# A change to a kernel

A Trainium2 kernel in raw Bass. Each change is traced through the code before it is run; then its result is given, and at the end why.

## The inputs

From the reference program:

~~~python
D_MODEL = 1024
BATCH = 1
SEQ = 256
DEPTH = 1
CHUNK = 64
Q_BLOCK = 128
RMS_EPS = 1e-6
ROPE_THETA = 10000.0
MAX_STREAM_OFFSET_CHUNKS = 512
DA_HEADS = 8
DA_HEAD_DIM = 64
DA_QK_WIDTH = DA_HEADS * 2 * DA_HEAD_DIM
DA_V_DIM = 2 * DA_HEAD_DIM
DA_V_WIDTH = DA_HEADS * DA_V_DIM
MLA_HEADS = 8
MLA_Q_RANK = 384
MLA_KV_RANK = 256
MLA_NOPE_DIM = 128
MLA_ROPE_DIM = 64
MLA_V_DIM = 128
MLA_QK_DIM = MLA_NOPE_DIM + MLA_ROPE_DIM
MLA_V_WIDTH = MLA_HEADS * MLA_V_DIM
IN_SPLITS = (DA_QK_WIDTH, DA_QK_WIDTH, DA_V_WIDTH, MLA_Q_RANK, MLA_KV_RANK, MLA_ROPE_DIM,
             D_MODEL, D_MODEL)
IN_COLS = sum(IN_SPLITS)
D_FF = ((8 * D_MODEL // 3 + 255) // 256) * 256
RET_HEADS = 8
RET_QK_DIM = 64
RET_V_DIM = 128
DSA_HEADS = 8
DSA_HEAD_DIM = 64
DSA_KV_LATENT = 128
IDX_HEADS = 8
IDX_DIM = 64
IDX_TOPK = 256
N_BUCKETS = 32
MAX_DISTANCE = 128
N_GROUPS = 4
EXPERTS_PER_GROUP = 4
N_EXPERTS = N_GROUPS * EXPERTS_PER_GROUP
EXPERT_FF = 256
EXPERT_TOPK = 2
MOE_BLOCK = 4096
def setup_inputs(seed=0):
    out = dict(first_inputs(seed))
    for name, value in second_inputs(seed + 1).items():
        if name != "x":
            out[name + "_2"] = value
    return out
def setup_inputs(seed=0):
    import zlib
    import numpy as np
    out = dict(_drawn_inputs(seed))
    spreads = {}
    factors = {'q_a_norm': 6.802,
     'kv_a_norm': 4.676,
     'b_ada_2': 8.0,
     'norm_mix_g_2': 5.597,
     'ret_gn_g_2': 8.0,
     'dsa_kv_norm_g_2': 8.0,
     'rel_bias_2': 6.849,
     'b_gate_2': 8.0,
     'norm_ffn_g_2': 5.275,
     'b_group_router_2': 8.0,
     'b_expert_router_2': 8.0}
    for name, (base, spread) in spreads.items():
        noise = np.random.default_rng([zlib.crc32(name.encode()), seed]).standard_normal(out[name].shape)
        drawn = base * np.exp(spread * noise) if base else spread * noise
        out[name] = __import__('jax').numpy.asarray(drawn.astype(out[name].dtype))
    for name, factor in factors.items():
        out[name] = (out[name] * factor).astype(out[name].dtype)
    return out
~~~

## The kernel

This version passes the check below. Parts that the changes do not touch are left out, as marked.

~~~python
from contextlib import ExitStack
import numpy as np
import concourse.bass as bass
from concourse import mybir
F32 = mybir.dt.float32
F32R = mybir.dt.float32r
I32 = mybir.dt.int32
ALU = mybir.AluOpType
ACT = mybir.ActivationFunctionType
AX = mybir.AxisListType
P = 128
D = 1024
S = 256
NT = S // P
DK = D // P
CHUNK = 64
HEADS = 8
W = 512
UK = 2
UW = UK * W
NSLOT = 4
# ... lines 22 to 35 left out
N_EXP = 16
GROUPS, PER_GROUP = 4, 4
# ... lines 38 to 44 left out
SC_W = P + S
# ... lines 46 to 69 left out
def shape_constants():
# ... lines 71 to 80 left out
    half = np.arange(32, dtype=np.float32)
# ... lines 82 to 118 left out
    for name, nk, engine in order:
# ... lines 120 to 130 left out
def plan_turns():
# ... lines 132 to 176 left out
    for number, (name, engine) in enumerate(order):
        count[engine] += 1
        turns[name] = (number, engine, count[engine])
        names.append(name)
    return turns, names
BLOCKS, BLOCK_NAMES, N_UNITS = plan_blocks()
# ... lines 183 to 190 stand in the diff
def gate_up_unit(p):
# ... lines 192 to 224 stand in the diff
    def __call__(self, instruction):
        self.mark(instruction)
# ... lines 227 to 230 left out
    def wait(self):
        self.engine.wait_ge(self.done, self.n)
def two_blocks(nc, ins, consts, one_hot_d, small_d, lambda_d, router_d, rel_rows, out):
    ctx = ExitStack()
    with ctx:
# ... lines 236 to 243 left out
        def sem(name):
            return ctx.enter_context(nc.semaphore(name))
# ... lines 246 to 249 left out
        a_hi = sb("a_hi", [P, DK, S], F32R)
        a_lo = sb("a_lo", [P, DK, S], F32R)
        b_hi = sb("b_hi", [P, 5, S], F32R)
        b_lo = sb("b_lo", [P, 5, S], F32R)
# ... lines 254 to 260 left out
        mix = sb("mix", [P, SC_W])
# ... lines 262 to 264 left out
        router_hi = sb("router_hi", [P, DK, 20], F32R)
        router_lo = sb("router_lo", [P, DK, 20], F32R)
# ... lines 267 to 273 left out
        bases = sb("bases", [P, 4], I32)
# ... lines 275 to 283 left out
        sco = psum("sco", [P, 2, W])
        ident = cst[:, C_ID:C_ID + P]
# ... lines 286 to 291 left out
        xn, _ = carve(0, NT, D)
# ... lines 293 to 311 left out
        n_small = len(SMALL)
        SP_W = n_small * P
        xn_lo, xn_hi = (arena_r[:, 2 * a * D:2 * (a + 1) * D].rearrange("p (t n) -> p t n", t=NT) for a in range(2))
        y_hi, y_lo = (arena_r[:, (2 + a) * D:(3 + a) * D] for a in range(2))
# ... lines 316 to 322 left out
        gates_p, slot_gate = arena[:, 5296:5328], arena[:, 5328:5344]
        y_slots = [lin[:, 1, :], turn[:, 1, :]]
# ... lines 325 to 336 left out
        def hi_tiles(u, n=1):
# ... lines 338 to 344 stand in the diff
        hid, _ = carve(4608, NT, EW)
        y_bank = [[lin[:, 2, :], lin[:, 3, :]], [sco[:, 0, :], sco[:, 1, :]]]
        cols = {}
        for name, n in (("neg_half", 4), ("ms", 4), ("lam", 12), ("pos", 2), ("nmax", 8), ("rsum", 8), ("rinv", 8),
                        ("best", 8), ("bn", 12), ("route", 32), ("gates", 32), ("half_r", 2)):
            at = sum(cols[c][1] for c in cols)
# ... lines 351 to 357 left out
        for name, width, eps, n, tokens in JOBS:
# ... lines 359 to 379 left out
        used = sem("units_used")
        evac = {"act": sem("blocks_evacuated_by_act"), "dve": sem("blocks_evacuated_by_dve")}
        turned = sem("turn_bank_filled")
        freed = {"act": sem("turn_bank_freed_by_act"), "dve": sem("turn_bank_freed_by_dve")}
# ... lines 384 to 414 left out
        xn_ready = sem("normalised_rows_ready")
# ... lines 416 to 438 left out
        route_in = sem("router_exponents_wanted")
# ... lines 440 to 446 stand in the diff
        placed = sem("places_of_tokens_ready")
        rows_hi_ready = sem("rows_of_tokens_hi_ready")
        rows_lo_ready = sem("rows_of_tokens_lo_ready")
        gates_ready = sem("gates_in_order_ready")
        side_filled = sem("spare_bank_filled")
        side_hi = sem("spare_bank_hi_ready")
# ... lines 453 to 458 stand in the diff
        pool_step = sem("pool_step")
# ... lines 460 to 486 left out
        def _(sp):
# ... lines 488 to 504 left out
            def load_slice(u, e, down, shift=0):
                if not down:
                    for half in range(2):
                        for w in ("w_ffn_gate", "w_ffn_up"):
                            free_slot(u, shift)
                            src = k_tiles(w)[:, 4 * half:4 * half + 4, bass.ds(e * EW, EW)]
                            sp.dma_start(raw[:, u % NSLOT, :].rearrange("p (k n) -> p k n", k=4), src)\
                              .then_inc(landed[u % NSLOT], 16)
                            u += 1
                else:
                    for k in range(2):
                        free_slot(u, shift)
                        src = ins["w_ffn_down"][0, bass.ds(e * EW + k * P, P), :]
                        sp.dma_start(raw[:, u % NSLOT, :], src).then_inc(landed[u % NSLOT], 16)
# ... lines 519 to 534 left out
            def free_raw(u):
# ... lines 536 to 542 stand in the diff
            def load_gate_up(p, e):
                u = gate_up_unit(p)
                for half in range(2):
                    for w in ("w_exp_gate_2", "w_exp_up_2"):
                        free_raw(u)
                        src = ins[w][0, bass.ds(e, 1)].rearrange("e (k p) n -> p (e k) n", p=P)
                        sp.dma_start(raw_tiles(u)[:, 0, :].rearrange("p (k n) -> p k n", k=4),
                                     src[:, 4 * half:4 * half + 4, :]).then_inc(landed[RAW_AT[u][0]], 16)
                        u += 1
            def load_down(p, e):
                u = down_unit(p)
                for k in range(2):
                    free_raw(u)
                    src = ins["w_exp_down_2"][0, bass.ds(e, 1)].rearrange("e f n -> (e f) n")
                    sp.dma_start(raw_tiles(u)[:, 0, :], src[k * P:(k + 1) * P, :]).then_inc(landed[RAW_AT[u][0]], 16)
# ... lines 558 to 580 stand in the diff
            sp.dma_start(x[:, 1, :], ins["x"][0, P:S, :]).then_inc(x_in[1], 16)
            load("in0", parts=(1, 2, 3))
            load("in1")
            with sp.Fori(1, 3) as i:
                for j in range(2):
                    load("in0", i * (2 * W) + j * W, i * 8, BLOCKS["in0"][1] + 4 * j, True)
            def load_early(n):
                if n == 0:
                    sp.wait_ge(rows_used, 1)
                if n == 1:
                    sp.wait_ge(roped_qk, 1)
                if n >= 3:
                    sp.wait_ge(ada_done, n - 2)
# ... lines 594 to 602 left out
            sp.dma_start(rows[:, 1, :], row_source("ln_mix_post")).then_inc(rows_in[1], 16)
# ... lines 604 to 640 left out
        def _(pool):
# ... lines 642 to 663 left out
            def norm_job(name):
                number, at, width, eps, n, n_act, n_dve, tokens = jobs[name]
# ... lines 666 to 706 left out
            def ada_early(n):
                k, half = n % DK, n // DK
# ... lines 709 to 762 left out
            pool.wait_ge(copied, HEADS)
# ... lines 764 to 770 stand in the diff
                                       hi_tiles(u)[:, 0, :].bitcast(F32), ALU.subtract).then_inc(lo_pool, 1)
            norm_jobs("fin.0", "fin.1")
        @block.scalar
        def _(act):
            split_at = [0]
# ... lines 776 to 782 stand in the diff
                    return
                s = u % NSLOT
                act.wait_ge(landed[s], 16 * (u // NSLOT + 1) + shift * 4)
                if u >= NSLOT or looped:
                    act.wait_ge(used, u - NSLOT + 1 + shift)
                act.activation(w_hi[:, s, :], raw[:, s, :], ACT.Copy).then_inc(hi_ready, 1)
            def split_to(n):
                while split_at[0] < min(n, N_UNITS):
                    split(split_at[0])
                    split_at[0] += 1
# ... lines 793 to 1117 left out
            split_to(u_next)
            act.wait_ge(x_ready, 2 * NT + 1)
# ... lines 1120 to 1149 stand in the diff
                for name in SIDE.get((p, step), ()):
                    act.wait_ge(side_filled, SIDE_ORDER.index(name) + 1)
                    if name.startswith("gather"):
                        act.activation(xc_hi[:, int(name[6:]), :], turn[:, 1, 0:SP_W], ACT.Copy).then_inc(side_hi, 1)
                    elif name.startswith("spread"):
                        c = slice(int(name[6:]) * P, (int(name[6:]) + 1) * P)
                        act.activation(spread[:, :, c], turn[:, 1, 0:SP_W].rearrange("p (q n) -> p q n", q=n_small),
                                       ACT.Copy).then_inc(side_free, 1)
# ... lines 1158 to 1188 stand in the diff
        @block.vector
        def _(dve):
            split_at = [0]
# ... lines 1192 to 1198 stand in the diff
                                          hi_tiles(u)[:, 0, :].bitcast(F32), ALU.subtract).then_inc(lo_ready, 1)
                    return
                s = u % NSLOT
                dve.wait_ge(hi_ready, u + 1 + shift)
                dve.tensor_tensor(w_lo[:, s, :], raw[:, s, :], w_hi[:, s, :].bitcast(F32), ALU.subtract)\
                   .then_inc(lo_ready, 1)
            def split_to(n):
                while split_at[0] < min(n, N_UNITS):
                    split(split_at[0])
                    split_at[0] += 1
# ... lines 1209 to 1216 left out
            def evacuate(name):
                number, u0, units, _, _ = BLOCKS[name]
                dve.wait_ge(used, u0 + units)
# ... lines 1220 to 1230 left out
                elif kind in ("pa", "ro"):
                    gate = gate1 if kind == "pa" else gate2
# ... lines 1233 to 1238 left out
                elif kind in ("pb", "do"):
                    gate = gate1 if kind == "pb" else gate2
# ... lines 1241 to 1701 left out
            dve.wait_ge(freed["act"], TURNS["ad9"][2])
# ... lines 1703 to 1707 left out
            dve.wait_ge(evac["dve"], BLOCKS["xo0"][4])
            dve.wait_ge(first_rows, 5)
            for t in range(NT):
                if t == 1:
# ... lines 1712 to 1714 left out
                    dve.wait_ge(used, u_next)
# ... lines 1716 to 1718 left out
                modulated("v", t, mod[:, 3 * D:4 * D])
# ... lines 1720 to 1725 stand in the diff
                return bass.AP(v.tensor, v.offset, [v.ap[0], v.ap[1], [0, n]])
# ... lines 1727 to 1731 left out
            dve.wait_ge(routed, 2)
# ... lines 1733 to 1742 left out
            dve.tensor_tensor(per(route_x, 4), gl, over(top, 4), ALU.subtract).then_inc(route_in, 1)
# ... lines 1744 to 1756 left out
            dve.wait_ge(routed, 3)
# ... lines 1758 to 1766 left out
            dve.tensor_copy(bases[:, :], choice[:, 0:4]).then_inc(bases_ready, 1)
            first_of(per(r_oh, 16), cst[:, C_W16:C_W16 + 16], 16, m)
            step(dve.scalar_tensor_tensor(out=r_em, in0=r_oh, scalar=2 * NEG, in1=r_em, op0=ALU.mult, op1=ALU.add))
            step(dve.tensor_reduce(v2, per(r_em, 16), AX.X, ALU.max))
# ... lines 1771 to 1777 stand in the diff
            step.mark(dve.tensor_scalar(w1, route_y, 1.0, None, ALU.add))
# ... lines 1779 to 1782 left out
            step.mark(dve.tensor_tensor(per(r_oh, 16), per(r_oh, 16), over(w1, 16), ALU.mult))
# ... lines 1784 to 1809 stand in the diff
                for name in SIDE.get((p, step_name), ()):
                    if name.startswith("gather"):
                        k = int(name[6:])
                        dve.wait_ge(side_hi, k + 1)
                        dve.tensor_tensor(xc_lo[:, k, :], turn[:, 1, 0:SP_W], xc_hi[:, k, :].bitcast(F32),
                                          ALU.subtract).then_inc(side_free, 1)
            expert_hidden(0)
            dve.tensor_copy(member[:, 8:16], sco[:, 1, 68:76]).then_inc(dve_step, 1)
# ... lines 1818 to 1823 left out
            step(dve.tensor_tensor(sel, sel, bass.AP(is_large.tensor, is_large.offset,
                                                     [is_large.ap[0], [0, 2 * NT], [1, n_small]]), ALU.mult))
            step(dve.tensor_tensor(sel, sel, by_row[:, :, 1:4], ALU.add))
            expert_lo(0)
            for t in range(NT):
                for q in range(n_small):
# ... lines 1830 to 1835 stand in the diff
                n = terms[0][2]
                out = gate_out[:, :, first:first + n]
                for a, (at, scalar, _) in enumerate(terms):
# ... lines 1839 to 1847 left out
            by_choice_of(5, [(5, pick(7), 3), (1, pick(4), 3)])
# ... lines 1849 to 1883 stand in the diff
                weighted(t, y_bank[t], mod[:, 5 * D:6 * D])
                step.wait()
                dve.tensor_tensor(x[:, t, :], x[:, t, :], xn[:, t, :], ALU.add).then_inc(x_ready, 1)
            dve.wait_ge(x_ready, 4 * NT)
            dve.wait_ge(rows_in[1], 32)
            for t in range(NT):
                wait_norm(f"fin.{t}")
                dve.scalar_tensor_tensor(out=xn[:, t, :], in0=x[:, t, :], scalar=rstd("fin", t), in1=rows[:, 1, :],
                                         op0=ALU.mult, op1=ALU.mult).then_inc(xn_ready, 1)
        @block.tensor
        def _(pe):
            turn_at = [0]
            unit_at = [0]
            def three(dst, l_hi, l_lo, r_hi, r_lo, start, stop):
                pe.matmul(dst, l_hi, r_hi, start=start, stop=False)
                pe.matmul(dst, l_hi, r_lo, start=False, stop=False)
                return pe.matmul(dst, l_lo, r_hi, start=False, stop=stop)
            def bank_free(name):
                number = BLOCKS[name][0]
                if number >= 2:
                    before = BLOCKS[BLOCK_NAMES[number - 2]]
                    pe.wait_ge(evac[before[3]], before[4])
# ... lines 1906 to 1910 left out
            def product_unit(name, part, shift=0, first=None, tokens=(0, 1)):
# ... lines 1912 to 1918 left out
                wh = w_hi[:, u % NSLOT, :].rearrange("p (k n) -> p k n", k=UK)
                wl = w_lo[:, u % NSLOT, :].rearrange("p (k n) -> p k n", k=UK)
                for k in range(min(UK, nk_all - part * UK)):
                    kt = part * UK + k
# ... lines 1923 to 1956 left out
            def block_loop(first, pairs, label, rows_count):
                number, u0, units, engine, count = BLOCKS[first]
# ... lines 1959 to 1969 left out
            def turn_bank(name):
# ... lines 1971 to 1973 left out
                if number >= 2:
                    _, engine, count = TURNS[TURN_NAMES[number - 2]]
# ... lines 1976 to 1997 left out
            def pairs_freed(name):
                _, engine, count = TURNS[name]
                pe.wait_ge(freed[engine], count)
# ... lines 2001 to 2110 left out
            def mlp(name, label, n, rows_label, count):
# ... lines 2112 to 2141 left out
                def last_down(e, u):
                    pe.wait_ge(freed["dve"], freed0 + e)
                    pe.wait_ge(lo_ready, u + 2)
                    for t in range(NT):
                        c = slice(t * P, (t + 1) * P)
                        for k in range(2):
                            s = (u + k) % NSLOT
                            for n_ in range(2):
                                wc = slice(n_ * W, (n_ + 1) * W)
                                i = three(y_bank[t][n_], b_hi[:, k, c], b_lo[:, k, c], w_hi[:, s, wc], w_lo[:, s, wc],
                                          False, k == 1)
                            if t == 1:
                                i.then_inc(used, 1)
                        if t == 0:
                            i.then_inc(first_rows, 1)
# ... lines 2157 to 2163 left out
                def down(e, u, first=False, shift=0, shift_e=0):
                    pe.wait_ge(freed["dve"], freed0 + e + shift_e)
                    for k in range(2):
                        pe.wait_ge(lo_ready, u + k + 1 + shift)
                        s = (u + k) % NSLOT
                        for n_ in range(2):
                            wc = slice(n_ * W, (n_ + 1) * W)
# ... lines 2171 to 2256 left out
            for i in range(HEADS + 2):
# ... lines 2258 to 2260 left out
                if i < HEADS:
# ... lines 2262 to 2264 left out
                    scores(sco[:, i % 2, :], idq_t[r, 4 + i // 2, :], idk_t[r, S:2 * S]).then_inc(scored, 1)
# ... lines 2266 to 2271 left out
                if i >= 2:
                    h = i - 2
                    pe.wait_ge(freed["act"], TURNS[f"dsp{h}"][2])
                    weigh(f"dso{h}", probs_t[:, h % 2, :], [dv[:, t, :] for t in range(NT)], 64)
            pe.wait_ge(freed["dve"], TURNS["dso7"][2])
# ... lines 2277 to 2281 left out
            block_by_rows("xo0", "mh", 3 * NT + 1, gate2, merged)
            block_by_rows("xo1")
# ... lines 2284 to 2302 stand in the diff
                    first, second = member[:, 0:GROUPS], member[:, GROUPS:2 * GROUPS]
                    pe.matmul(sco[:, 1, 64:68], every, first, start=True, stop=False)
                    pe.matmul(sco[:, 1, 64:68], every, second, start=False, stop=True)
                    pe.matmul(sco[:, 1, 68:72], before, first, start=True, stop=True)
                    pe.matmul(sco[:, 1, 72:76], every, first, start=True, stop=False)
                    pe.matmul(sco[:, 1, 72:76], before, second, start=False, stop=True).then_inc(routed, 1)
            def units_ready(u, n):
                for engine, ready in (("dve", lo_ready), ("pool", lo_pool)):
                    counts = [LO_BY[v][1] for v in range(u, u + n) if LO_BY[v][0] == engine]
                    if counts:
                        pe.wait_ge(ready, max(counts))
            def gate_up_products(t, hi, lo, u, half, k):
                kt = 4 * half + k
                rh, rl = (v[:, :, k * EW:(k + 1) * EW] for v in (hi_tiles(u + 2 * half, 2), lo_tiles(u + 2 * half, 2)))
                return three(lin[:, t, :].rearrange("p (a n) -> p a n", a=2), hi, lo, rh, rl, kt == 0, kt == DK - 1)
            def expert_first():
# ... lines 2319 to 2324 stand in the diff
                        for k in range(4):
# ... lines 2326 to 2331 stand in the diff
                            i.then_inc(used, 2)
            def side(p, step):
                for name in SIDE.get((p, step), ()):
                    n = SIDE_ORDER.index(name)
                    if n:
                        pe.wait_ge(side_free, n)
                    b = turn[:, 1, :]
                    if name.startswith("gather"):
                        k = int(name[6:])
# ... lines 2341 to 2346 stand in the diff
                            i = pe.matmul(b[:, 0:SP_W], xn_lo[:, t, c], to, start=False, stop=t == NT - 1)
                    elif name.startswith("spread"):
                        t = int(name[6:])
                        for q in range(n_small):
# ... lines 2351 to 2358 stand in the diff
                            for t in range(NT):
                                g = gates_p[:, N_EXP * t + members[0]:N_EXP * t + members[-1] + 1]
                                i = pe.matmul(b[:, c], place[:, t, q * P:(q + 1) * P].bitcast(F32), g, start=t == 0,
                                              stop=t == NT - 1)
# ... lines 2363 to 2387 stand in the diff
                        i = pe.transpose(turn[:, 0, at:at + P], hid[:, t, k * P:(k + 1) * P], ident)
# ... lines 2389 to 2437 stand in the diff
            "w_gate_2", "b_gate_2", "w_o_2", "norm_ffn_g_2", "w_exp_gate_2", "w_exp_up_2", "w_exp_down_2",
# ... lines 2439 to 2465 left out
~~~

## The check

Each version is built for the chip and then run in the instruction-level simulator with its race detector on. The run must end, and the outputs must be finite and agree with the reference within bounds. A version can fail by a data race, a semaphore race, a deadlock, NaN or inf, wrong values, a read of memory that it has not written, or a refusal by the build. The simulator fills memory that was never written with NaN and refuses most reads of bytes that still belong to an earlier tile.

## Change 1, to the kernel above

~~~diff
--- before.py
+++ after.py
@@ -183,8 +183,8 @@
 TURNS, TURN_NAMES = plan_turns()
 DENSE = 5
 SMALL = [range(5, 8), range(8, 12), range(12, 16)]
+WORK = [0, 1, 2, *SMALL[0], *SMALL[1], 3, *SMALL[2], 4]
 U_MOE = BLOCKS["MOE"][1]
-U_RING = U_MOE + 6
 AHEAD = 6
 N_RAW = 12
 N_HI = 2 * NSLOT
@@ -192,33 +192,41 @@
     return U_MOE + (0, 6)[p] if p < 2 else U_MOE + 10 + 6 * (p - 2)
 def down_unit(p):
     return U_MOE + 4 if p == 0 else N_UNITS - 2 if p == N_EXP - 1 else gate_up_unit(p + 1) + 4
+def dense(p):
+    return WORK[p] < DENSE
 def small_group(p):
-    return next(q for q, members in enumerate(SMALL) if p in members)
+    return next((q for q, members in enumerate(SMALL) if WORK[p] in members), None)
+def opens_group(p):
+    return not dense(p) and WORK[p] == SMALL[small_group(p)][0]
+def closes_group(p):
+    return not dense(p) and WORK[p] == SMALL[small_group(p)][-1]
+def follows_group(p):
+    return p < N_EXP and dense(p) and p > 0 and closes_group(p - 1)
 def plan_slots():
-    ring_raw = [4, 5, 6, 7, 8, 9, 10, 11, 2, 3, 0, 1]
-    ring_hi = [2, 3, 6, 7, 0, 1, 4, 5]
+    by_pool = [u for q in range(N_EXP) if not dense(q) for u in (gate_up_unit(q) + 1, down_unit(q))]
     raw_at, hi_at, lo_by = [], [], []
     raw_last, raw_count, hi_last = {}, {}, {}
     count = {"dve": 0, "pool": 0}
     for u in range(N_UNITS):
-        ring = u >= U_RING
-        r = ring_raw[(u - U_RING) % N_RAW] if ring else u % NSLOT
-        h = ring_hi[(u - U_RING) % N_HI] if ring else u % NSLOT
+        ring = u >= U_MOE
+        r = (u - U_MOE) % N_RAW if ring else u % NSLOT
+        h = (u - U_MOE) % N_HI if ring else u % NSLOT
         raw_count[r] = raw_count.get(r, 0) + 1
         raw_at.append((r, raw_count[r], raw_last.get(r)))
         hi_at.append((h, hi_last.get(h)))
         raw_last[r] = hi_last[h] = u
         if not ring:
             hi_last[NSLOT + h] = u
-        engine = "pool" if u >= gate_up_unit(DENSE) and (u - U_RING) % 3 == 1 else "dve"
+        engine = "pool" if u in by_pool else "dve"
         count[engine] += 1
         lo_by.append((engine, count[engine]))
     return raw_at, hi_at, lo_by
 RAW_AT, HI_AT, LO_BY = plan_slots()
-SIDE = {(0, "down"): ["slot_gates", "gather0"], (0, "mid"): ["gather1"], (0, "gate_up"): ["gather2"],
-        (1, "mid"): ["gather3"], (1, "gate_up"): ["gather4"], (1, "down"): ["gather5"],
-        (2, "mid"): ["gather6"], (2, "gate_up"): ["gather7"], (2, "down"): ["spread0"], (3, "mid"): ["spread1"]}
-SIDE_ORDER = ["slot_gates"] + [f"gather{k}" for k in range(DK)] + ["spread0", "spread1"]
+SIDE = {(0, "down"): ["gather0"], (0, 1): ["gather1"], (0, 3): ["gather2"], (0, 5): ["gather3"],
+        (0, "gate_up"): ["gather4"], (1, 1): ["gather5"], (1, 3): ["gather6"], (1, 5): ["gather7"],
+        (1, "gate_up"): ["spread0"], (1, "down"): ["spread1", "slot_gates"]}
+SIDE_ORDER = [f"gather{k}" for k in range(DK)] + ["spread0", "spread1", "slot_gates"]
+assert SIDE_ORDER == [name for names in SIDE.values() for name in names]
 class Counted:
     def __init__(self, engine, done):
         self.engine, self.done, self.n = engine, done, 0
@@ -338,7 +346,7 @@
             h = HI_AT[u][0]
             return (w_hi if h < NSLOT else w_lo)[:, h % NSLOT:h % NSLOT + n, :]
         def lo_tiles(u, n=1):
-            if u < U_RING:
+            if u < U_MOE:
                 return w_lo[:, u % NSLOT:u % NSLOT + n, :]
             return slots(u, n, raw_r, rows_r, mod_r, arena_r[:, 11776:13824].rearrange("p (s n) -> p s n", s=2))
         act_s, _ = carve(4096, NT, EW)
@@ -440,7 +448,6 @@
         route_e = sem("router_exponentials_ready")
         first_rows = sem("sums_of_first_token_block")
         routed = sem("router_logits_ready")
-        routed_out = sem("router_logits_out")
         extra_in = sem("expert_constants_landed")
         grouped = sem("group_choice_ready")
         bases_ready = sem("first_experts_ready")
@@ -453,6 +460,7 @@
         side_free = sem("spare_bank_freed")
         slots_hi = sem("slot_sums_hi_ready")
         slots_lo = sem("slot_sums_lo_ready")
+        slots_done = sem("slot_sums_ready")
         y_done = sem("expert_sums_ready")
         dve_step = sem("dve_step")
         act_step = sem("act_step")
@@ -536,7 +544,7 @@
                 before = RAW_AT[u][2]
                 if before is None:
                     return
-                if before < U_RING:
+                if before < U_MOE:
                     sp.wait_ge(lo_ready, LO_BY[before][1])
                 else:
                     sp.wait_ge(used, before + 1)
@@ -558,23 +566,26 @@
                     u += 1
             def load_experts():
                 load_gate_up(0, 0)
+                sp.wait_ge(evac["dve"], BLOCKS["gt3"][4])
                 load_down(0, 0)
-                sp.wait_ge(evac["dve"], BLOCKS["gt3"][4])
                 sp.wait_ge(scored, 3 * HEADS)
                 sp.wait_ge(used, BLOCKS["xo1"][1])
                 sp.wait_ge(xn_ready, 4 * NT)
                 sp.wait_ge(bases_ready, 1)
                 why = "a first expert is one of a few constants"
-                base = [nc.values_load(bases[0:1, a:a + 1], [mybir.EngineType.SP], min_val=1, max_val=12,
-                                       skip_runtime_bounds_check_because=why) for a in range(4)]
-                experts = [0] + [base[0] + j for j in range(DENSE - 1)]
-                for q, members in enumerate(SMALL):
-                    experts += [base[1 + q] + j for j in range(len(members))]
-                load_gate_up(1, experts[1])
+                first = {}
+                def expert(p):
+                    q = small_group(p)
+                    a = 0 if q is None else 1 + q
+                    if a not in first:
+                        first[a] = nc.values_load(bases[0:1, a:a + 1], [mybir.EngineType.SP], min_val=1, max_val=12,
+                                                  skip_runtime_bounds_check_because=why)
+                    return first[a] + (WORK[p] - (1 if q is None else SMALL[q][0]))
+                load_gate_up(1, expert(1))
                 for p in range(1, N_EXP):
                     if p + 1 < N_EXP:
-                        load_gate_up(p + 1, experts[p + 1])
-                    load_down(p, experts[p])
+                        load_gate_up(p + 1, expert(p + 1))
+                    load_down(p, expert(p))
             sp.dma_start(x[:, 0, :], ins["x"][0, 0:P, :]).then_inc(x_in[0], 16)
             sp.dma_start(rows[:, 0, :], row_source("ln_mix_pre")).then_inc(rows_in[0], 16)
             load("in0", parts=(0,))
@@ -764,7 +775,7 @@
             pool.wait_ge(turned, TURNS["dsp7"][0] + 1)
             pool.dma_start(extra[:, 0:X_END], consts[:, C_END:C_END + X_END]).then_inc(extra_in, 16)
             norm_jobs("v.0", "v.1")
-            for u in range(U_RING, N_UNITS):
+            for u in range(U_MOE, N_UNITS):
                 if LO_BY[u][0] == "pool":
                     pool.wait_ge(hi_ready, u + 1)
                     pool.tensor_tensor(lo_tiles(u)[:, 0, :], raw_tiles(u)[:, 0, :],
@@ -776,7 +787,7 @@
             unit_at = [0]
             sq_at = [0]
             def split(u, shift=0, looped=False):
-                if u >= U_RING:
+                if u >= U_MOE:
                     act.wait_ge(landed[RAW_AT[u][0]], 16 * RAW_AT[u][1])
                     act.wait_ge(used, HI_AT[u][1] + 1)
                     act.activation(hi_tiles(u)[:, 0, :], raw_tiles(u)[:, 0, :], ACT.Copy).then_inc(hi_ready, 1)
@@ -1120,30 +1131,27 @@
             squares("v.0", [x[:, 0, :]])
             split_to(u_next + LEAD)
             rows_hi("v", 0)
-            split_to(u_next + 4)
+            split_to(u_next + 6)
+            act.wait_ge(xn_ready, 3 * NT + 1)
+            act.activation(xn_hi[:, 0, :], xn[:, 0, :], ACT.Copy).then_inc(rows_hi_ready, 1)
             act.wait_ge(x_ready, 2 * NT + 2)
             squares("v.1", [x[:, 1, :]])
             unit_at[0] = u_next
             rows_hi("v", 1)
             act.wait_ge(xn_ready, 4 * NT)
-            for t in range(NT):
-                act.activation(xn_hi[:, t, :], xn[:, t, :], ACT.Copy).then_inc(rows_hi_ready, 1)
-            act.wait_ge(routed, 1)
-            act.activation(mix[0:20, 0:S], sco[0:20, 0, 0:S], ACT.Copy).then_inc(routed_out, 1)
+            act.activation(xn_hi[:, 1, :], xn[:, 1, :], ACT.Copy).then_inc(rows_hi_ready, 1)
             act.wait_ge(route_in, 1)
             act.activation(route_x, route_x, ACT.Exp).then_inc(route_e, 1)
-            split_to(U_MOE + 5)
             act.wait_ge(route_in, 2)
             act.activation(route_y, route_y, ACT.Exp).then_inc(route_e, 1)
             act.activation(st("route", 30, 1), st("neg_half", 0, 1), ACT.Silu)
-            split_to(U_MOE + 6)
             def expert_silu(p):
                 act.wait_ge(used, gate_up_unit(p) + 4)
-                for t in range(NT if p < DENSE else 1):
+                for t in range(NT if dense(p) else 1):
                     act.activation(act_s[:, t, :], lin[:, t, 0:EW], ACT.Silu).then_inc(silud, 1)
             def expert_hi(p):
                 act.wait_ge(turned, TURNS[f"moe{p}"][0] + 1)
-                n = S if p < DENSE else P
+                n = S if dense(p) else P
                 act.activation(b_hi[:, 0:2, 0:n], turn[:, 0, 0:2 * n].rearrange("p (k n) -> p k n", k=2), ACT.Copy)\
                    .then_inc(turn_hi, 1)
             def side(p, step):
@@ -1158,31 +1166,42 @@
                     else:
                         act.activation(slot_gate[:, 0:N_EXP - DENSE], turn[:, 1, 0:N_EXP - DENSE], ACT.Copy)\
                            .then_inc(side_free, 1)
+            def slot_sums_hi(p):
+                if follows_group(p + 1):
+                    act.wait_ge(slots_done, sum(follows_group(a) for a in range(p + 2)))
+                else:
+                    act.wait_ge(used, down_unit(p) + 2)
+                for n in range(2):
+                    act.activation(y_hi[:, n * W:(n + 1) * W], y_slots[n], ACT.Copy).then_inc(slots_hi, 1)
+            u = gate_up_unit(1)
             expert_silu(0)
             expert_hi(0)
-            split_to(U_RING + 2)
+            split_to(u + 2)
             side(0, "down")
-            split_to(U_RING + AHEAD)
-            side(0, "mid")
-            split_to(U_RING + AHEAD + 2)
+            split_to(u + 4)
+            for kt in (1, 3, 5):
+                split_to(u + AHEAD - 1 + kt // 2)
+                side(0, kt)
+            split_to(u + AHEAD + 2)
             expert_silu(1)
             side(0, "gate_up")
-            split_to(U_RING + AHEAD + 4)
+            split_to(u + AHEAD + 4)
             for p in range(1, N_EXP):
                 u = gate_up_unit(p + 1) + AHEAD
                 expert_hi(p)
-                split_to(u + 2)
-                side(p, "mid")
+                for kt in (1, 3, 5):
+                    split_to(u + 1 + kt // 2)
+                    side(p, kt)
+                    if kt == 3 and closes_group(p) and follows_group(p + 1):
+                        slot_sums_hi(p)
                 split_to(u + 4)
                 if p + 1 < N_EXP:
                     expert_silu(p + 1)
                 side(p, "gate_up")
                 split_to(u + 6)
                 side(p, "down")
-                if p >= DENSE and p == SMALL[small_group(p)][-1]:
-                    act.wait_ge(used, down_unit(p) + 2)
-                    for n in range(2):
-                        act.activation(y_hi[:, n * W:(n + 1) * W], y_slots[n], ACT.Copy).then_inc(slots_hi, 1)
+                if closes_group(p) and not follows_group(p + 1):
+                    slot_sums_hi(p)
             for t in range(NT):
                 act.wait_ge(x_ready, 3 * NT + t + 1)
                 squares(f"fin.{t}", [x[:, t, :]])
@@ -1192,7 +1211,7 @@
             unit_at = [0]
             step = Counted(dve, dve_step)
             def split(u, shift=0):
-                if u >= U_RING:
+                if u >= U_MOE:
                     if LO_BY[u][0] == "dve":
                         dve.wait_ge(hi_ready, u + 1)
                         dve.tensor_tensor(lo_tiles(u)[:, 0, :], raw_tiles(u)[:, 0, :],
@@ -1720,6 +1739,11 @@
             unit_at[0] = u_next
             dve.nop().then_inc(evac["dve"], 1)
             rows_lo("v", 1)
+            split_to(u_next + 6)
+            for t in range(NT):
+                dve.wait_ge(rows_hi_ready, t + 1)
+                dve.tensor_tensor(xn_lo[:, t, :], xn[:, t, :], xn_hi[:, t, :].bitcast(F32), ALU.subtract)\
+                   .then_inc(rows_lo_ready, 1)
             def per(v, n):
                 return v.rearrange("p (t n) -> p t n", t=NT)
             def over(v, n):
@@ -1771,7 +1795,6 @@
             step(dve.tensor_tensor(per(r_em, 16), per(r_em, 16), over(v2, 16), ALU.is_equal))
             dve.tensor_tensor(route_y, v2, v1, ALU.subtract).then_inc(route_in, 1)
             first_of(per(r_em, 16), cst[:, C_W16:C_W16 + 16], 16, m)
-            split_to(U_MOE + 5)
             dve.wait_ge(route_e, 2)
             total, w1 = st("route", 10, 2), st("route", 12, 2)
             step.mark(dve.tensor_reduce(total, per(route_x, 4), AX.X, ALU.add))
@@ -1784,26 +1807,25 @@
             step.mark(dve.tensor_tensor(per(r_em, 16), per(r_em, 16), over(route_y, 16), ALU.mult))
             step.wait()
             step(dve.tensor_tensor(st("gates"), r_oh, r_em, ALU.add))
-            split_to(U_MOE + 6)
             silus = [2 * N_FFN]
             def expert_hidden(p):
-                tokens = NT if p < DENSE else 1
+                tokens = NT if dense(p) else 1
                 silus[0] += tokens
                 dve.wait_ge(silud, silus[0])
                 for t in range(tokens):
                     if p == 0:
                         gate = st("gates", N_EXP * t, 1)
-                    elif p < DENSE:
-                        gate = gates_p[:, N_EXP * t + p:N_EXP * t + p + 1]
+                    elif dense(p):
+                        gate = gates_p[:, N_EXP * t + WORK[p]:N_EXP * t + WORK[p] + 1]
                     else:
-                        gate = slot_gate[:, p - DENSE:p - DENSE + 1]
+                        gate = slot_gate[:, WORK[p] - DENSE:WORK[p] - DENSE + 1]
                     i = dve.scalar_tensor_tensor(out=hid[:, t, :], in0=act_s[:, t, :], scalar=gate,
                                                  in1=lin[:, t, EW:2 * EW], op0=ALU.mult, op1=ALU.mult)
                 i.then_inc(hid_ready, 1)
             def expert_lo(p):
                 turn_pairs[0] += 1
                 dve.wait_ge(turn_hi, turn_pairs[0])
-                n = S if p < DENSE else P
+                n = S if dense(p) else P
                 dve.tensor_tensor(b_lo[:, 0:2, 0:n], turn[:, 0, 0:2 * n].rearrange("p (k n) -> p k n", k=2),
                                   b_hi[:, 0:2, 0:n].bitcast(F32), ALU.subtract).then_inc(freed["dve"], 1)
             def side(p, step_name):
@@ -1830,6 +1852,8 @@
                     i = dve.tensor_scalar(place[:, t, q * P:(q + 1) * P], extra[:, X_COUNT:X_COUNT + P],
                                           sel[:, NT + t, q:q + 1], sel[:, t, q:q + 1], ALU.is_equal, ALU.mult)
             i.then_inc(placed, 1)
+            u = gate_up_unit(1)
+            split_to(u + 4)
             gate_in = per(st("gates"), N_EXP)
             gate_out = per(gates_p, N_EXP)
             def by_choice_of(first, terms):
@@ -1849,35 +1873,36 @@
             by_choice_of(8, [(8, pick(8), 4), (4, pick(5), 4)])
             by_choice_of(12, [(12, pick(9), 4), (8, pick(6), 4)])
             dve.nop().then_inc(gates_ready, 1)
-            dve.wait_ge(rows_hi_ready, NT)
-            for t in range(NT):
-                dve.tensor_tensor(xn_lo[:, t, :], xn[:, t, :], xn_hi[:, t, :].bitcast(F32), ALU.subtract)\
-                   .then_inc(rows_lo_ready, 1)
-            split_to(U_RING + 2)
+            def slot_sums_lo(p):
+                q = small_group(p)
+                for n in range(2):
+                    dve.wait_ge(slots_hi, 2 * q + n + 1)
+                    dve.tensor_tensor(y_lo[:, n * W:(n + 1) * W], y_slots[n],
+                                      y_hi[:, n * W:(n + 1) * W].bitcast(F32), ALU.subtract).then_inc(slots_lo, 1)
             side(0, "down")
-            split_to(U_RING + AHEAD)
-            side(0, "mid")
-            split_to(U_RING + AHEAD + 2)
+            for kt in (1, 3, 5):
+                split_to(u + AHEAD - 1 + kt // 2)
+                side(0, kt)
+            split_to(u + AHEAD + 2)
             expert_hidden(1)
             side(0, "gate_up")
-            split_to(U_RING + AHEAD + 4)
+            split_to(u + AHEAD + 4)
             for p in range(1, N_EXP):
                 u = gate_up_unit(p + 1) + AHEAD
                 expert_lo(p)
-                split_to(u + 2)
-                side(p, "mid")
+                for kt in (1, 3, 5):
+                    split_to(u + 1 + kt // 2)
+                    side(p, kt)
+                    if kt == 3 and closes_group(p) and follows_group(p + 1):
+                        slot_sums_lo(p)
                 split_to(u + 4)
                 if p + 1 < N_EXP:
                     expert_hidden(p + 1)
                 side(p, "gate_up")
                 split_to(u + 6)
                 side(p, "down")
-                if p >= DENSE and p == SMALL[small_group(p)][-1]:
-                    q = small_group(p)
-                    for n in range(2):
-                        dve.wait_ge(slots_hi, 2 * q + n + 1)
-                        dve.tensor_tensor(y_lo[:, n * W:(n + 1) * W], y_slots[n],
-                                          y_hi[:, n * W:(n + 1) * W].bitcast(F32), ALU.subtract).then_inc(slots_lo, 1)
+                if closes_group(p) and not follows_group(p + 1):
+                    slot_sums_lo(p)
             dve.wait_ge(freed["act"], TURNS["ad11"][2])
             for t in range(NT):
                 dve.wait_ge(y_done, t + 1)
@@ -2284,19 +2309,13 @@
             turn_first("v", 3 * NT + 1)
             pe.wait_ge(route_lo, 1)
             pe.wait_ge(copied, HEADS)
+            def route_block(t):
+                for k in range(DK):
+                    m = three(sco[:, 1, 20 * t:20 * t + 20], a_hi[:, k, t * P:(t + 1) * P], a_lo[:, k, t * P:(t + 1) * P],
+                              router_hi[:, k, :], router_lo[:, k, :], k == 0, k == DK - 1)
+                m.then_inc(routed, 1)
             def route(t, kt):
-                if (t, kt) == (0, DK - 1):
-                    pairs_freed("v.3")
-                    for k in range(DK):
-                        m = three(sco[0:20, 0, 0:S], router_hi[:, k, :], router_lo[:, k, :], a_hi[:, k, :],
-                                  a_lo[:, k, :], k == 0, k == DK - 1)
-                    m.then_inc(routed, 1)
-                if (t, kt) == (1, 1):
-                    pe.wait_ge(routed_out, 1)
-                    for b in range(NT):
-                        m = pe.transpose(sco[:, 1, b * 20:b * 20 + 20], mix[0:20, b * P:(b + 1) * P], ident[0:20, 0:20])
-                    m.then_inc(routed, 1)
-                if (t, kt) == (1, 5):
+                if (t, kt) == (1, 3):
                     pe.wait_ge(extra_in, 16)
                     pe.wait_ge(grouped, 1)
                     every, before = ones[:, :].broadcast_to([P, P]), extra[:, X_BEFORE:X_BEFORE + P]
@@ -2319,6 +2338,9 @@
                 u = gate_up_unit(0)
                 for t in range(NT):
                     c = slice(t * P, (t + 1) * P)
+                    if t == 1:
+                        pairs_freed("v.3")
+                        route_block(1)
                     for half in range(2):
                         pairs_freed(f"v.{2 * t + half}")
                         units_ready(u + 2 * half, 2)
@@ -2326,6 +2348,7 @@
                             kt = 4 * half + k
                             i = gate_up_products(t, a_hi[:, kt, c], a_lo[:, kt, c], u, half, k)
                             if (t, kt) == (0, 5):
+                                route_block(0)
                                 turn_second("v", 3 * NT + 1)
                             route(t, kt)
                         if t == 1:
@@ -2341,6 +2364,7 @@
                         c = slice(k * P, (k + 1) * P)
                         if k == 0:
                             pe.wait_ge(rows_lo_ready, NT)
+                            pe.wait_ge(placed, 1)
                         for t in range(NT):
                             to = place[:, t, :]
                             pe.matmul(b[:, 0:SP_W], xn_hi[:, t, c], to, start=t == 0, stop=False)
@@ -2351,8 +2375,6 @@
                             c = slice(q * P, (q + 1) * P)
                             i = pe.transpose(b[:, c], place[:, t, c].bitcast(F32), ident)
                     else:
-                        pairs_freed("v.3")
-                        pe.wait_ge(placed, 1)
                         pe.wait_ge(gates_ready, 1)
                         for q, members in enumerate(SMALL):
                             c = slice(members[0] - DENSE, members[-1] + 1 - DENSE)
@@ -2363,25 +2385,40 @@
                     i.then_inc(side_filled, 1)
             def expert_gate_up(p):
                 u = gate_up_unit(p)
+                q = small_group(p)
                 for half in range(2):
                     units_ready(u + 2 * half, 2)
                     for k in range(4):
                         kt = 4 * half + k
-                        if p < DENSE:
+                        if q is None:
                             for t in range(NT):
                                 c = slice(t * P, (t + 1) * P)
                                 i = gate_up_products(t, a_hi[:, kt, c], a_lo[:, kt, c], u, half, k)
                         else:
-                            q = small_group(p)
                             c = slice(q * P, (q + 1) * P)
                             i = gate_up_products(0, xc_hi[:, kt, c], xc_lo[:, kt, c], u, half, k)
-                    i.then_inc(used, 2)
-                    if half == 0:
-                        side(p - 1, "mid")
+                        if kt == 3 or kt == 7:
+                            i.then_inc(used, 2)
+                        side(p - 1, kt)
                 side(p - 1, "gate_up")
+            def gate_up_after_group(p):
+                u = gate_up_unit(p)
+                for t in range(NT):
+                    c = slice(t * P, (t + 1) * P)
+                    if t == 1:
+                        pe.wait_ge(slots_lo, 2 * small_group(p - 1) + 2)
+                    for half in range(2):
+                        units_ready(u + 2 * half, 2)
+                        if (t, half) == (0, 1):
+                            expert_down(p - 1)
+                        for k in range(4):
+                            kt = 4 * half + k
+                            i = gate_up_products(t, a_hi[:, kt, c], a_lo[:, kt, c], u, half, k)
+                        if t == 1:
+                            i.then_inc(used, 2 + 2 * half)
             def expert_turn(p):
                 pe.wait_ge(hid_ready, N_FFN + p + 1)
-                tokens = NT if p < DENSE else 1
+                tokens = NT if dense(p) else 1
                 for k in range(2):
                     for t in range(tokens):
                         at = (k * tokens + t) * P
@@ -2389,49 +2426,68 @@
                 i.then_inc(turned, 1)
             def expert_down(p):
                 u = down_unit(p)
+                q = small_group(p)
                 pe.wait_ge(freed["dve"], TURNS[f"moe{p}"][2])
                 for k in range(2):
                     units_ready(u + k, 1)
                     wh, wl = hi_tiles(u + k)[:, 0, :], lo_tiles(u + k)[:, 0, :]
                     for n in range(2):
                         wc = slice(n * W, (n + 1) * W)
-                        if p < DENSE:
+                        if q is None:
                             for t in range(NT):
                                 c = slice(t * P, (t + 1) * P)
                                 i = three(y_bank[t][n], b_hi[:, k, c], b_lo[:, k, c], wh[:, wc], wl[:, wc],
                                           p == 0 and k == 0, False)
                         else:
-                            members = SMALL[small_group(p)]
                             i = three(y_slots[n], b_hi[:, k, 0:P], b_lo[:, k, 0:P], wh[:, wc], wl[:, wc],
-                                      p == members[0] and k == 0, p == members[-1] and k == 1)
-                    i.then_inc(used, 1)
+                                      opens_group(p) and k == 0, closes_group(p) and k == 1)
+                    if not follows_group(p + 1):
+                        i.then_inc(used, 1)
+                    elif k == 1:
+                        i.then_inc(slots_done, 1)
+            def last_down(p):
+                u = down_unit(p)
+                pe.wait_ge(freed["dve"], TURNS[f"moe{p}"][2])
+                units_ready(u, 2)
+                for t in range(NT):
+                    c = slice(t * P, (t + 1) * P)
+                    for k in range(2):
+                        wh, wl = hi_tiles(u + k)[:, 0, :], lo_tiles(u + k)[:, 0, :]
+                        for n in range(2):
+                            wc = slice(n * W, (n + 1) * W)
+                            i = three(y_bank[t][n], b_hi[:, k, c], b_lo[:, k, c], wh[:, wc], wl[:, wc], False, k == 1)
+                    i.then_inc(y_done, 1)
             def spread_sums(q):
-                last = q == n_small - 1
                 for n in range(2):
                     pe.wait_ge(slots_lo, 2 * q + n + 1)
                     for t in range(NT):
                         to = spread[:, q, t * P:(t + 1) * P]
                         pe.matmul(y_bank[t][n], to, y_hi[:, n * W:(n + 1) * W], start=False, stop=False)
-                        i = pe.matmul(y_bank[t][n], to, y_lo[:, n * W:(n + 1) * W], start=False, stop=last)
-                        if last and n == 1:
-                            i.then_inc(y_done, 1)
+                        pe.matmul(y_bank[t][n], to, y_lo[:, n * W:(n + 1) * W], start=False, stop=False)
             banks_free("xo0")
             expert_first()
             expert_turn(0)
             expert_down(0)
             side(0, "down")
             expert_gate_up(1)
-            for p in range(1, N_EXP):
+            for p in range(1, N_EXP - 1):
+                if follows_group(p):
+                    spread_sums(small_group(p - 1))
                 expert_turn(p)
-                if p + 1 < N_EXP:
-                    expert_gate_up(p + 1)
-                if p == DENSE:
-                    pe.wait_ge(side_free, len(SIDE_ORDER))
-                if p > DENSE and p == SMALL[small_group(p)][0]:
-                    spread_sums(small_group(p) - 1)
+                if follows_group(p + 1):
+                    gate_up_after_group(p + 1)
+                    continue
+                expert_gate_up(p + 1)
+                if opens_group(p):
+                    if dense(p - 1):
+                        pe.wait_ge(side_free, len(SIDE_ORDER))
+                    else:
+                        spread_sums(small_group(p - 1))
                 expert_down(p)
                 side(p, "down")
             spread_sums(n_small - 1)
+            expert_turn(N_EXP - 1)
+            last_down(N_EXP - 1)
 _WEIGHTS = ["x", "positions", "w_in", "w_uq", "w_ukv", "w_proj_a", "w_proj_b", "w_o", "w_ffn_gate", "w_ffn_up",
             "w_ffn_down", "ln_mix_pre", "ln_mix_post", "ln_ffn_pre", "ln_ffn_post", "c_2", "w_ada_2", "b_ada_2",
             "norm_mix_g_2", "w_in_2", "ret_gn_g_2", "w_dsa_kv_up_2", "rel_bias_2", "w_ret_out_2", "w_dsa_out_2",
~~~

### Trace

1. Hunks in order.
- Planning: `WORK` gives the expert at each position; `U_RING` goes and the ring starts at `U_MOE`; `RAW_AT`, `HI_AT`, `LO_BY`, `SIDE` and `SIDE_ORDER` are rebuilt.
- `lo_tiles`: units from `U_MOE` get their lo half in the raw slot.
- Semaphores: `routed_out` removed, `slots_done` added.
- SP: `free_raw` threshold; `load_down(0, 0)` moves behind the gt3 wait; base registers are loaded lazily.
- Pool: the loop starts at `U_MOE`.
- ACT: `xn_hi` copies earlier, `mix` copy of logits gone, side work at kt 1, 3, 5, new `slot_sums_hi`.
- DVE: `xn_lo` before routing, new split points, `slot_sums_lo`.
- PE: `route_block` into sco bank 1, `gate_up_after_group`, `last_down`, changed `used` increments.

2. Names and sizes. `WORK` has 3+3+4+1+4+1 = 16 entries. Groups close at p = 5, 9, 14; `follows_group` holds at 10 and 15. `follows_group(16)` stops at `p < N_EXP`. `SIDE` flattened gives gather0..7, spread0, spread1, slot_gates, so the assert holds.

3. Unit numbers relative to `U_MOE`: gate_up(0) 0-3, down(0) 4-5, gate_up(1) 6-9, gate_up(2) 10-13, down(1) 14-15; gate_up(10) 58-61, down(9) 62-63; gate_up(15) 88-91, down(14) 92-93, down(15) 94-95. SP loads in that order. All pairs start even, so neither mod 12 nor mod 8 splits a pair.

4. Does the lo half in raw collide? ACT's hi for unit 4 goes to h = 4, which is w_lo slot 0. `hi_last[NSLOT + h]` holds the last earlier user, and ACT waits `used` past it. Raw reuse waits `used >= before + 1` for ring units and `lo_ready` for earlier units, whose lo half lives in w_lo. The thresholds agree.

5. Raw slots 4 and 5 are now filled by down(0) after only `evac["dve"]` gt3, before `xn_ready` and `bases_ready`. The argument order `raw_r, rows_r, mod_r` suggests these are `rows`. The last reader of those bytes is in left-out lines. Nothing printed reads `rows` between gt3 and the final norm, which waits `rows_in[1]` 32. This stays a residual risk.

6. Router. `route_block(0)` at (0,5) follows `pairs_freed` v.0 and v.1, so all kt of token block 0 are in a_hi/a_lo. `route_block(1)` follows v.3. The output is [tokens, 20] at columns 0 and 20 of sco bank 1, the layout of the removed transposes. Block 1's start clears bits, not data (the Trainium skill's PSUM page), and block 0 is complete. `routed` reaches 1, 2, then 3 at (1,3), matching DVE's waits for 2 and 3. PE's write to columns 64-76 waits `grouped`.

7. `xn_lo` shares arena 0:2048 with `xn`. Is `xn` still needed when DVE overwrites it? DVE has passed `rows_lo("v", 1)`, so the transposes are done, and `rows_hi_ready` t+1 covers ACT's read. Can this hang? ACT needs turned v.3; PE issues that at (0,5) after units 2-3, split before that point as the passing order required. ACT's `split_to(u_next + 6)` needs `used` only up to relative -2, which xo1 supplies. It does not hang.

8. First expert transition. DVE `split_to(u + 4)` wants hi of units 8 and 9. ACT makes them after `side(0, "down")`, which needs gather0 from PE, which needs `placed` (incremented before that DVE split), `rows_lo_ready` 2 and down(0). `expert_lo(0)` came earlier, so no cycle. Gather1 at kt 1 waits `side_free` 1, which DVE gives after `by_choice_of`. ACT's unit 10 needs `used` 3, unit 11 needs 4, unit 12 needs 5; PE is at 6 after down(0). The bank turn[:, 1] was freed by the v.3 wait in `expert_first`, so that dropped wait is covered. `slot_gates` comes last: ACT writes `slot_gate` in `side(1, "down")`, and DVE first reads it in `expert_hidden(3)` after the silud of `expert_silu(3)`, later in ACT's FIFO.

9. Middle case p = 9, G = 58. Before it `used` is 58. PE: turn(9), t=0 half 0 into lin 0, then `expert_down(9)`, which wants units 62 and 63. ACT split these in iteration 8, where unit 63 needs `used` 56, given by gate_up(9). The down increments `slots_done` to 1. ACT in iteration 9 splits unit 64 (needs 57) and 65 (needs 58), then waits `slots_done >= 1`: reachable. DVE follows with `slots_lo` 3 and 4. PE t=1 waits 4 before writing lin 1, which is `y_slots[0]`; hence no bank conflict. ACT and DVE stay apart because each n has its own `slots_hi` count.

10. `used` at t=1: +2 then +4, giving 60 and 64. Could the +4 release down units early? Both down units were read before t=1, and PE matmuls complete in order, so the total is sound. `expert_silu(10)` waits 62 and is met by 64; t=0 is complete by then.

11. At p=10 `spread_sums(1)` waits 3 and 4. Then gate_up(11) uses lin 0 after `hid_ready` for position 10. At p=11, `dense(10)` selects the already satisfied `side_free` wait; `expert_down(11)` opens y_slots after `slots_lo` 4. At p=5 the old form remains: counts 1 and 2, and at p=6 `spread_sums(0)` precedes `expert_down(6)`. y_hi rewrites at 9 and 14 follow `slots_done`, behind the earlier spread reads.

12. End. p=14 gives `slots_done` 2, matching the sum over range(16). Units 94 and 95 need `used` 87 and 88. Then `spread_sums(2)`, turn(15) and `last_down(15)`, which closes all four y banks at k == 1 and gives `y_done` 1 and 2. DVE reads lin 2,3 while PE writes sco. `last_down` gives no `used`, so that count stops at relative 94; the ring's own waits never ask for more. The final `rows` load is left out.

13. Values. `expert(p)` gives base0 + `WORK - 1` for the dense ones and base + offset for the small ones, equal to the old list permuted; gates use `WORK[p]` and `WORK[p] - DENSE`. The order of sums changes only rounding. Pool units (17, 26, ...) come from the same `LO_BY` on all engines.

14. No fault is met in the printed lines. The riskiest printed access is PE's t=1 write to lin 1 over the slot sums, closed by `pe.wait_ge(slots_lo, 2 * small_group(p - 1) + 2)`. What remains is the earlier fill of raw slots 4 and 5. The forecast is a pass.

Verdict before the run: it passes the check (chance of passing: 77 in 100).

### Result

The version passed the check.

## Why change 1 passed

A near version failed with a data race:

~~~text
RaceCondition: Single-core race (core 0)
READ(arena_r_52) without proper synchronization with prior op WRITE(arena_r_52) which is DVE instruction #787, but this READ is only synchronized with DVE instructions through #785.
Prior Instruction I-4697 : DVE TensorScalarPtr out=[dt.float32r@arena_r_52_set+13952:[[14736, 128], [1, 128]]] in=[dt.float32@probs_set+896:[[1536, 128], [1, 128]], dt.float32@arena_set+5247:[[14736, 128], [1, 1]], dt.float32@arena_set+5241:[[14736, 128], [1, 1]]] op0=AluOpType.is_equal reverse0=False op1=AluOpType.mult reverse1=False apply_transpose=False is_tensor_scalar_addr=False is_scalar_tensor_tensor=False is_tensor_tensor_scan=False negate_second_output=False 
[cut]
~~~

From that version to this one:

~~~diff
--- before.py
+++ after.py
@@ -1193,6 +1193,6 @@
                     split_to(u + 1 + kt // 2)
                     side(p, kt)
-                if closes_group(p) and follows_group(p + 1):
-                    slot_sums_hi(p)
+                    if kt == 3 and closes_group(p) and follows_group(p + 1):
+                        slot_sums_hi(p)
                 split_to(u + 4)
                 if p + 1 < N_EXP:
@@ -1894,6 +1894,6 @@
                     split_to(u + 1 + kt // 2)
                     side(p, kt)
-                if closes_group(p) and follows_group(p + 1):
-                    slot_sums_lo(p)
+                    if kt == 3 and closes_group(p) and follows_group(p + 1):
+                        slot_sums_lo(p)
                 split_to(u + 4)
                 if p + 1 < N_EXP:
@@ -2365,4 +2365,5 @@
                         if k == 0:
                             pe.wait_ge(rows_lo_ready, NT)
+                            pe.wait_ge(placed, 1)
                         for t in range(NT):
                             to = place[:, t, :]
@@ -2375,6 +2376,4 @@
                             i = pe.transpose(b[:, c], place[:, t, c].bitcast(F32), ident)
                     else:
-                        pairs_freed("v.3")
-                        pe.wait_ge(placed, 1)
                         pe.wait_ge(gates_ready, 1)
                         for q, members in enumerate(SMALL):
~~~

The place most easily broken is the first reader of `place`. DVE writes it with `tensor_scalar(..., ALU.is_equal, ALU.mult)` and signals completion with `i.then_inc(placed, 1)`. The old `SIDE_ORDER` began with `slot_gates`, whose branch held `pe.wait_ge(placed, 1)`. That one wait also covered every later gather on PE. The change moves `slot_gates` to the end, so `gather0` becomes the first reader. Here `if k == 0:` holds both `rows_lo_ready` and `pe.wait_ge(placed, 1)`. The later gathers, the spreads and `slot_gates` follow on PE.

The other gather waits cannot stand in: DVE raises `rows_lo_ready` before routing, well before it writes `place`.

The near version left the `placed` wait in the `slot_gates` branch. Its message names DVE instruction #787, a write of 128 columns of `arena_r_52` with `op0=AluOpType.is_equal` and `op1=AluOpType.mult`, which is the form of the `place` write. The read was ordered only through #785. The message cuts off before the reader; likely it is a gather matmul with `place[:, t, :]` as its operand. The deciding rule comes from the code and the message: a cross-engine read needs a wait that covers the write. The Trainium skill's architecture page agrees that engines synchronize only through semaphores. The `pairs_freed("v.3")` dropped beside it is covered by the one in `expert_first`.

On a chip. No chip run of this version is shown, and a pass in the simulator leaves that open.

The trace in hindsight. The forecast was right. Step 8 decided it as far as the trace went: it states that gather0 "needs `placed` (incremented before that DVE split)", but uses this only against a cycle, and never asks who orders `place` now that `slot_gates` is last. Step 14 names the `lin` 1 write instead.

Step 7 is false in "needs `used` only up to relative -2": units 0 to 3 take hi slots 0 to 3, whose last users include unit -1, so one of them waits for relative 0.

Step 5 rested on left-out lines about slots 4 and 5; the pass settles that doubt for the simulator only, as it does step 12's note on the final `rows` load.

To carry over. When a reordering moves a task that held a wait from first to last, find each buffer that wait covered for the tasks behind it and check that the new first reader waits for that buffer's writer.
